# A change to a kernel

A Trainium2 kernel in raw Bass. Each change is traced through the code before it is run; then its result is given, and at the end why.

## The inputs

From the reference program:

~~~python
D_MODEL = 1024
BATCH = 1
SEQ = 256
DEPTH = 2
HEAD_DIM = 64
HGRN_WIDTH = D_MODEL // 4
HGRN_HEADS = HGRN_WIDTH // HEAD_DIM
HGRN_KEY_DIM = HEAD_DIM
HGRN_VAL_DIM = HEAD_DIM
HGRN_KEY_WIDTH = HGRN_HEADS * HGRN_KEY_DIM
HGRN_CHUNK = 64
ATTN_WIDTH = 3 * D_MODEL // 8
ATTN_HEADS = ATTN_WIDTH // HEAD_DIM
DILATED_PAIRS = ((128, 1), (512, 4), (2048, 16))
ATTN_BLOCK = 128
NUM_BUCKETS = 32
MAX_DISTANCE = 2048
SSM_WIDTH = D_MODEL - HGRN_WIDTH - ATTN_WIDTH
SSM_HEADS = SSM_WIDTH // HEAD_DIM
SSM_GROUPS = 2
SSM_STATE = 128
SSM_CONV = 4
SSM_CHUNK = 64
SSM_CONV_CH = SSM_WIDTH + 2 * SSM_GROUPS * SSM_STATE
MIX_WIDTH = HGRN_WIDTH + ATTN_WIDTH + SSM_WIDTH
IN_SIZES = (HGRN_KEY_WIDTH, HGRN_KEY_WIDTH, HGRN_WIDTH, HGRN_WIDTH, ATTN_WIDTH, ATTN_WIDTH, ATTN_WIDTH, SSM_WIDTH, SSM_CONV_CH, SSM_HEADS)
IN_COLS = 2 * HGRN_KEY_WIDTH + 2 * HGRN_WIDTH + 3 * ATTN_WIDTH + SSM_WIDTH + SSM_CONV_CH + SSM_HEADS
PEER_HEADS = 8
PEER_NKEYS = 128
PEER_DKEY = 128
def setup_inputs(seed=0):
    out = dict(first_inputs(seed))
    for name, value in second_inputs(seed + 1).items():
        if name != "x":
            out[name + "_2"] = value
    return out
def setup_inputs(seed=0):
    import zlib
    import numpy as np
    out = dict(_drawn_inputs(seed))
    spreads = {}
    factors = {'hgrn_norm_w': 5.056,
     'q_norm_w': 8.0,
     'k_norm_w': 8.0,
     'rel_bias': 2.783,
     'ssm_d': 4.402,
     'ffn_norm_w': 8.0,
     'ret_gn_2': 8.0,
     'sg_ln_2': 8.0,
     'norm_xa_2': 8.0,
     'norm_mem_2': 8.0,
     'norm_ffn_2': 3.745,
     'final_norm_2': 2.852}
    for name, (base, spread) in spreads.items():
        noise = np.random.default_rng([zlib.crc32(name.encode()), seed]).standard_normal(out[name].shape)
        drawn = base * np.exp(spread * noise) if base else spread * noise
        out[name] = jnp.asarray(drawn.astype(out[name].dtype))
    for name, factor in factors.items():
        out[name] = (out[name] * factor).astype(out[name].dtype)
    return out
~~~

## The kernel

This version passes the check below. Parts that the changes do not touch are left out, as marked.

~~~python
from collections import defaultdict
from contextlib import ExitStack, contextmanager
import numpy as np
import concourse.bass as bass
from concourse import mybir
ALU = mybir.AluOpType
ACT = mybir.ActivationFunctionType
AX = mybir.AxisListType
F32 = mybir.dt.float32
F32R = mybir.dt.float32r
U32 = mybir.dt.uint32
P = 128
T = 256
D = 1024
TT = T // P
KD = D // P
DEPTH = 2
# ... lines 18 to 30 left out
HC = PEER_HEADS * 2
CHUNK = 64
SPANS = [32, 16, 8, 4, 2, 1]
MASKED = [16, 8, 4, 2, 1]
TINY = 1e-36
# ... lines 36 to 47 stand in the diff
RET_HEADS, RET_V = 4, 128
D_FF = 2816
KF = D_FF // P
HYBRID_BLOCKS = [
    ("w_in", 0, KD, 0, 512), ("w_in", 0, KD, 512, 256), ("w_in", 0, KD, 768, 512), ("w_in", 0, KD, 1280, 512),
# ... lines 53 to 56 left out
HI_SLOTS, RAW_SLOTS, CHUNK_SIZE = 4, 8, 1024
# ... lines 58 to 103 left out
CHUNKS = second_chunks()
# ... lines 105 to 120 left out
N_COMMON = 3 * P + 16
# ... lines 122 to 124 left out
class Steps:
    def __init__(self, before=None):
        self.known = before
        self.marks, self.per, self.turns, self.semaphores = {}, {}, {}, {}
class Program:
    def __init__(self, engine, own_name, steps):
        self.e, self.own_name, self.steps = engine, own_name, steps
        self.path, self.counts, self.layer = [], defaultdict(int), None
    def count(self, name=None, stream=None):
        counted = stream or self.own_name
        self.counts[counted] += 1
        if name:
            name = self.named(name)
            assert name not in self.steps.marks, name
# ... lines 139 to 144 stand in the diff
        for l in range(n):
            self.layer = f"{name}{l}"
            yield l
        self.layer = None
    @contextmanager
    def loop(self, name, turns):
        name = self.named(name)
        base = self.counts
        self.steps.turns[name] = turns
        with self.e.Fori(0, turns) as i:
            self.path.append((name, i, base))
            self.counts = defaultdict(int)
            yield i
        for counted, n in self.counts.items():
            self.steps.per[name, counted] = n
            base[counted] += turns * n
        self.path.pop()
        self.counts = base
    def value(self, counted, loops, value, back=0):
        known = self.steps.known
        semaphore = self.steps.semaphores[counted]
        if known is None:
            return semaphore, 1
        mine = {name: i for name, i, _ in self.path}
        shared = [loop for loop, _ in loops if loop in mine]
        moving = []
        for loop, base in loops:
# ... lines 172 to 185 left out
    def at(self, name, back=0):
        if self.steps.known is None:
            return self.steps.semaphores["dma_start"], 1
        marks = self.steps.known.marks
        if self.named(name) in marks:
            return self.value(*marks[self.named(name)], back)
        last = [f"{name}@hybrid{DEPTH - 1}"]
        return self.value(*marks[next(k for k in (name, *last) if k in marks)], back)
    def mine(self, lag=0):
        loops = [(loop, base[self.own_name]) for loop, _, base in self.path]
        return self.value(self.own_name, loops, self.counts[self.own_name] - lag)
# ... lines 197 to 221 left out
        at = 2 * (T + P) + REL + n * P
# ... lines 223 to 226 left out
        at = h * (T + P)
# ... lines 228 to 230 left out
    at = 4 * (T + P)
# ... lines 232 to 237 left out
def build(nc, dram, out, steps):
    ctx = ExitStack()
    with ctx:
        def sb(name, shape, dt=F32):
            return ctx.enter_context(nc.sbuf_tensor(name, shape, dt))
        for name in ("vector", "scalar", "tensor", "pool", *(f"dma_w{n}" for n in range(RAW_SLOTS)), "dma_down0", "dma_down1", "dma_up0",
                     "dma_up1", "dma_start", "dma_const", "dma_params", "dma_bias_out", "dma_bias_in", "dma_out", "dma_spill"):
            steps.semaphores[name] = ctx.enter_context(nc.semaphore(name))
        X = sb("x_res", [P, TT, D])
        with nc.sbuf_tensor("h_t", [P, KD, T], F32) as HT:
            pass
        HT_LO = sb("h_t_lo", [P, KD, T], F32R)
        with nc.sbuf_tensor("ring_lo", [P, RAW_SLOTS, CHUNK_SIZE], F32R) as RAW_LO:
            pass
        RING = sb("ring", [P, 2, 4096])
        RAW = RING[:, :, :].rearrange("p a (b n) -> p (a b) n", n=CHUNK_SIZE)
        COMMON = sb("common_sb", [P, N_COMMON])
        with nc.sbuf_tensor("hot_second", [P, 2, GROUP, 2, 64], F32R) as HOT2:
# ... lines 256 to 258 left out
        LB = sb("lower", [P, 16])
        STAT = sb("stat", [P, 128])
        with nc.sbuf_tensor("one_hot", [P, 3072], F32) as ONE:
            pass
        with nc.sbuf_tensor("hot_first", [P, 2, GROUP, P], F32R) as HOT1, \
                nc.sbuf_tensor("hot_mask", [P, GROUP, 64], F32) as MASK:
            pass
        with ExitStack() as second:
            second.enter_context(nc.sbuf_tensor("before_ya", [P, 3 * 512], F32))
# ... lines 268 to 270 left out
        KEYS = sb("keys", [P, P])
        with nc.sbuf_tensor("arena", [P, 32768], F32) as ARENA:
            pass
        with ExitStack() as second:
            def over(name, shape, dt=F32R):
                return second.enter_context(nc.sbuf_tensor(name, shape, dt))
# ... lines 277 to 280 left out
            W_HI = over("w_hi", [P, HI_SLOTS, CHUNK_SIZE])
# ... lines 282 to 285 left out
        with nc.sbuf_tensor("out_hi", [P, OUT_SLOTS, D], F32R) as OUT_HI:
            pass
        with nc.sbuf_tensor("held_lo", [P, HELD, 512], F32R) as HELD_LO:
            pass
        DOWN_HI, DOWN_LO = sb("down_hi", [P, 2, 2 * D], F32R), sb("down_lo", [P, 2, 2 * D], F32R)
        UP_HI, UP_LO = sb("up_hi", [P, 2, 2 * D], F32R), sb("up_lo", [P, 2, 2 * D], F32R)
        with nc.sbuf_tensor("hk_t", [P, 2, T], F32) as HK, nc.sbuf_tensor("gate_parts", [P, T, 2], F32R) as PARTS, \
                nc.sbuf_tensor("held_hi", [P, 2, 512], F32R) as HELD_HI:
            pass
        HT_HI = sb("h_t_hi", [P, KD, T], F32R)
        PS = ctx.enter_context(nc.psum_tensor("ps", [P, 8, 512], F32))
# ... lines 297 to 324 left out
        (MIX, BIAS, DT, DC, CD, HANK, QKT, SUM, RISE, GRAM, CROSS, RESET), _ = carve(
            mix_at, TT * D, AT_HEADS * (T + P), 6 * T, T, TT * 64, AT_HEADS * T, 6 * T, 2 * T, 2 * T, 4 * T, 2 * T, 2 * T)
# ... lines 327 to 334 left out
        (PQ, SC, SC2, CAND, EQ, TOPV, TOPI, TOPF, BESTI, KI, KF_, BESTV, OFF), end = carve(
            after_scr, PEER_HEADS * T, TT * HC * P, HC * P, *[PEER_HEADS * 256] * 2, *[HC * TOPK] * 3, P,
            2 * P, 2 * P, TT * P, TT * P)
# ... lines 338 to 344 left out
        BESTV, OFF = (split(a, "p (t n) -> p t n", t=TT) for a in (BESTV, OFF))
# ... lines 346 to 349 left out
        G = split(ARENA[:, 0:GATES], "p (t n) -> p t n", t=T)
        (SPAR, _, MT, MK, MV, _, Z3, YA, QKVG, ZG, GT, MER, QKR, QKT2, DM, MEMW), _ = carve(
            after_scr, N_SPAR, KD * T, KD * T, KD * T, TT * D, HI_SLOTS * CHUNK_SIZE, N_Z3, 2 * T, TT * 1536,
            TT * 512, TT * 3 * D, TT * D, TT * 512, 4 * T, 4 * (T + P), DEPTH * KD)
# ... lines 354 to 357 left out
        ABC, RT, R = DM[:, 0:4 * T], SCR_[:, 2 * T:6 * T], QKR
# ... lines 359 to 362 left out
        QKVG, ZG, GT, QKR, R, VN, YC = (split(a, "p (t n) -> p t n", t=TT) for a in (QKVG, ZG, GT, QKR, R, VN, YC))
# ... lines 364 to 377 left out
        def weight_block(sp, blocks, tag, l, j):
# ... lines 379 to 381 left out
            for half in range(2):
                kk = k // 2
                first = half * kk
# ... lines 385 to 389 left out
        def peer_block(sp, which, b, slot, l, name=None):
            n = 2 * D
            if which == "down":
                ap = bass.AP(tensor=dram["peer_down"].tensor, offset=l * (NKEYS * NKEYS * D) + b * (2 * P * D),
                             ap=[[D, P], [P * D, 2], [1, D]])
                view = RING[:, slot, 0:n].rearrange("p (j n) -> p j n", j=2)
            else:
                ap = bass.AP(tensor=dram["peer_up"].tensor, offset=l * (NKEYS * NKEYS * D) + b * (2 * D),
                             ap=[[NKEYS * D, P], [1, n]])
                view = RING[:, slot, n:2 * n]
            sp.e.dma_start(view, ap).then_inc(*sp.count(name, f"dma_{which}{slot}"))
        def gate_group(n):
            return ARENA[:, n * GROUP * 64:(n + 1) * GROUP * 64].rearrange("p (j n) -> p j n", j=GROUP)
        def gate_sums(name, n):
            bank = GATE_BANKS[name][n % 2]
# ... lines 405 to 410 stand in the diff
            return (2 * SPLIT.index(b) + j) % OUT_SLOTS
        def out_slot_free(b, j):
            n = 2 * SPLIT.index(b) + j
            if n < OUT_SLOTS:
                return f"out_mm{2 * n + 1}1"
            return f"out_mm{SPLIT[(n - OUT_SLOTS) // 2]}{(n - OUT_SLOTS) % 2}"
        def held_slot(b):
            return HELD_HI[:, SPLIT.index(b) % 2, :]
        def up_raw(b, j):
            return RING[:, b % 2, (2 + j) * D:(3 + j) * D]
# ... lines 421 to 466 left out
        def product(pe, tag, blocks, j, kind, src, bank, free=(), first=True, last=True):
            _, _, k, _, w = blocks[j]
# ... lines 469 to 487 left out
        def block_pieces(block):
            _, _, _, c0, w = block
            n = TT * w // 256 if c0 < 2560 else -(-w // P)
            return [(i, i == n - 1) for i in range(n)]
        def product_piece(pe, blocks, j, kind, n):
            _, _, k, _, w = blocks[j]
# ... lines 494 to 504 left out
        def hybrid_pool(p):
            for l in p.layers("hybrid", DEPTH):
                p.e.wait_ge(*p.at("hybrid_start"))
                p.e.wait_ge(*p.mine())
                p.e.tensor_tensor(LB[:, 15:16], COMMON[:, 0:1], COMMON[:, 0:1], ALU.add).then_inc(*p.count())
# ... lines 510 to 523 left out
        def hybrid_scalar(a, l):
# ... lines 525 to 532 left out
            for t in range(TT):
                a.e.activation(HV[:, t, :], PS[:, 2 + t, 0:HG_W], ACT.Copy).then_inc(*a.count("h1_ev" if t else None))
            a.e.wait_ge(*a.at("sum"))
            a.e.activation(RISE, SUM, ACT.Exp).then_inc(*a.count())
            a.e.wait_ge(*a.at("fall64"))
            a.e.activation(W64, W64, ACT.Exp, scale=-1.0).then_inc(*a.count("decay64"))
# ... lines 539 to 544 left out
            def tokens_out(j):
                _, _, _, c0, w = HYBRID_BLOCKS[j]
# ... lines 547 to 569 left out
            for s in (0, 64):
                a.e.activation(grams[s:s + 32, :, :, s + 32:s + 64],
                               PS[s:s + 32, 6:8, :].rearrange("p i (n t) -> p i n t", t=P)[:, :, :, s + 32:s + 64],
                               ACT.Copy).then_inc(*a.count("merge32" if s else None))
# ... lines 574 to 585 left out
            a.e.activation(DT[0:SS_HEADS, 0, :], PS[0:SS_HEADS, 3, T:2 * T], ACT.Copy).then_inc(*a.count("h5_ev"))
            a.e.wait_ge(*a.at("dt_neg"))
            a.e.activation(DT[0:SS_HEADS, 3, :], DT[0:SS_HEADS, 2, :], ACT.Exp).then_inc(*a.count())
            a.e.wait_ge(*a.mine())
            a.e.activation(DT[0:SS_HEADS, 3, :], DT[0:SS_HEADS, 3, :], ACT.Ln, bias=1.0).then_inc(*a.count())
            a.e.activation(STAT[0:SS_HEADS, 56:57], hpar("a_log")[0:SS_HEADS], ACT.Exp).then_inc(*a.count("dt_log"))
# ... lines 592 to 598 left out
            for n in range(5):
                a.e.wait_ge(*a.at(f"pt{n}"))
                w = min(4, 18 - 4 * n) * P
                a.e.activation(PT.rearrange("p h k t -> p (h k t)")[:, n * 512:n * 512 + w], PS[:, 4 + n % 4, 0:w],
                               ACT.Copy).then_inc(*a.count(f"pt{n}_ev"))
# ... lines 604 to 612 left out
            a.e.activation(SCORE, SCORE, ACT.Exp).then_inc(*a.count("dec_exp"))
# ... lines 614 to 616 left out
            for j in (10, 11):
                a.e.wait_ge(*a.at(f"h{j}_mm"))
                for b in range(2):
                    h = 4 * (j - 10) + 2 * b
                    a.e.activation(PQ[:, h:h + 2, :].rearrange("p h t -> p (h t)"), PS[:, 2 * (j % 2) + b, :],
                                   ACT.Copy).then_inc(*a.count(f"h{j}_ev" if b else None))
            for t in range(TT):
                a.e.wait_ge(*a.at(f"key_mm{t}"))
                for b in range(4):
# ... lines 626 to 648 stand in the diff
                a.e.activation(to[:, slot, :], raw(which, slot), ACT.Copy).then_inc(*a.count(name))
            def up_high(b, j):
                a.e.wait_ge(*a.at(f"up_in{b}{j}"))
                a.e.wait_ge(*a.at(out_slot_free(b, j)))
                a.e.activation(OUT_HI[:, out_slot(b, j), :], up_raw(b, j), ACT.Copy).then_inc(*a.count(f"up_hi{b}{j}"))
# ... lines 654 to 660 stand in the diff
                if b:
                    for n in GROUPS_OF[b - 1]:
# ... lines 663 to 676 stand in the diff
                a.e.activation(GELU[:, b, :], PS[:, 4 + b, :], ACT.Gelu_apprx_tanh).then_inc(*a.count(name))
            def coef_high(b, name):
                a.e.activation(COEF_HI[:, b, :], GELU[:, b, :], ACT.Copy).then_inc(*a.count(name))
            a.e.wait_ge(*a.at("act_in_first"))
            a.e.wait_ge(*a.at(f"outb_gate{GROUPS_OF_TOKENS - 1}"))
            with a.loop("peer", BLOCKS // 4 - 1):
                a.e.wait_ge(*a.at("act_in0", back=1))
                a.e.wait_ge(*a.at("coef_lo0", back=1))
                gelu(0, "gelu0")
                a.e.wait_ge(*a.at("down0"))
                high("down", 0, "down_hi0")
                a.e.wait_ge(*a.at("coef0"))
                a.e.wait_ge(*a.at("out0", back=1))
                coef_high(0, "coef_hi0")
                a.e.wait_ge(*a.at("up1", back=1))
                a.e.wait_ge(*a.at("out1", back=1))
                high("up", 1, "up_hi1")
                a.e.wait_ge(*a.at("act_in1"))
                a.e.wait_ge(*a.at("coef_lo1", back=1))
# ... lines 696 to 699 left out
                a.e.wait_ge(*a.at("out1", back=1))
# ... lines 701 to 718 left out
        def hybrid_tensor(pe, l):
# ... lines 720 to 877 left out
            for t in range(TT):
                for h in range(PEER_HEADS):
                    for c in range(2):
                        r = 64 * c
                        m = pe.e.matmul(PS[:, 4 * t + 2 * c + h // 4, (h % 4) * P:(h % 4 + 1) * P],
                                        PQ[r:r + 64, h, t * P:(t + 1) * P], KEYS[r:r + 64, :], start=True, stop=True)
                m.then_inc(*pe.count(f"key_mm{t}"))
            def act_half(b, bank, j):
                for kc in range(KD):
                    m = pe.e.matmul(PS[:, bank, j * T:(j + 1) * T],
# ... lines 888 to 899 stand in the diff
                if n >= 2:
                    pe.e.wait_ge(*pe.at(f"{name}_low{n - 2}"))
                for j in range(GROUP):
                    at = j % 4 * P
# ... lines 904 to 935 stand in the diff
                        pe.e.wait_ge(*pe.at(f"held_lo{b}"))
                        pe.e.wait_ge(*pe.at(f"up_lo{b}{j}"))
                        for t in range(TT):
                            o = slice(j * T + t * P, j * T + (t + 1) * P)
                            hi, lo = held_slot(b)[:, o], HELD_LO[:, b, o]
                            for half in range(2):
                                c = slice(half * 512, (half + 1) * 512)
                                w_hi, w_lo = OUT_HI[:, out_slot(b, j), c], RAW_LO[:, 4 * (b % 2) + 2 + j, c]
                                for x, w in ((hi, w_hi), (hi, w_lo), (lo, w_hi)):
# ... lines 945 to 953 stand in the diff
            def act_in_parts(b):
                for j in range(2):
                    for kc in range(KD):
                        o = slice(j * D + kc * P, j * D + (kc + 1) * P)
                        passes = ((DOWN_HI, HT_HI), (DOWN_HI, HT_LO), (DOWN_LO, HT_HI))
# ... lines 959 to 962 left out
            def out_of_parts(b, last=False):
                for j in range(2):
                    for t in range(TT):
                        for half in range(2):
                            o = slice(j * D + half * 512, j * D + (half + 1) * 512)
                            c = slice(j * T + t * P, j * T + (t + 1) * P)
                            passes = ((COEF_HI, UP_HI), (COEF_HI, UP_LO), (COEF_LO, UP_HI))
                            for n, (x, w) in enumerate(passes):
                                m = pe.e.matmul(PS[:, 2 * t + half, :], x[:, b, c], w[:, b, o], start=False,
                                                stop=last and j == 1 and n == 2, skip_group_check=True)
# ... lines 973 to 978 stand in the diff
                pe.e.wait_ge(*pe.at("down_lo1", back=1))
                pe.e.wait_ge(*pe.at("gelu1", back=1))
                act_in_parts(1).then_inc(*pe.count("act_in1"))
                pe.e.wait_ge(*pe.at("up_lo0", back=1))
# ... lines 983 to 999 left out
        def hybrid_vector(v, l):
# ... lines 1001 to 1014 left out
            v.e.tensor_copy(STAT[:, 0:2], LB[:, l * 2 + 10:l * 2 + 12]).then_inc(*v.count())
# ... lines 1016 to 1050 left out
            for b in range(3):
                v.e.tensor_tensor(BIAS1[:, 2 * b:2 * b + 2, :],
                                  PS[:, 4 + b, :].rearrange("p (h s) -> p h s", h=2),
                                  PHASE[:, 0:T].unsqueeze(1).broadcast_to([P, 2, T]), ALU.add).then_inc(*v.count())
# ... lines 1055 to 1081 left out
            for n, span in enumerate(MASKED + [0]):
# ... lines 1083 to 1087 left out
                v.e.tensor_copy(LB[:, 14:15], COMMON[:, 0:1]).then_inc(*v.count())
# ... lines 1089 to 1222 left out
            turn_vector(v, "mx", HT, KD, hpar("mix_norm"))
            add_to_x(v, "h", HYBRID_BLOCKS, (8, 9))
            v.e.wait_ge(*v.mine())
            norm_vector(v, "n2", X)
            turn_vector(v, "n2", HT, KD, hpar("ffn_norm"))
# ... lines 1228 to 1237 stand in the diff
                    return ap.unsqueeze(2).broadcast_to([P, GROUP, w])
                if n >= 2:
                    v.e.wait_ge(*v.at(f"{name}_gate{n - 2}"))
                v.e.tensor_tensor(HOT1[:, n % 2, :, :], IOTA.unsqueeze(1).broadcast_to([P, GROUP, P]),
                                  each(HK[:, 0, at:at + GROUP], P), ALU.is_equal).then_inc(*v.count())
                v.e.wait_ge(*v.mine(1))
                v.e.tensor_tensor(MASK[:, :, :], IOTA[:, half * 64:(half + 1) * 64].unsqueeze(1).broadcast_to([P, GROUP, 64]),
                                  each(HK[:, 1, at:at + GROUP], 64), ALU.is_equal).then_inc(*v.count())
                v.e.wait_ge(*v.mine())
                v.e.tensor_tensor(HOT2[:, n % 2, :, :, :], MASK[:, :, :].unsqueeze(2).broadcast_to([P, GROUP, 2, 64]),
                                  PARTS[:, at:at + GROUP, :].bitcast(F32).unsqueeze(3).broadcast_to([P, GROUP, 2, 64]),
# ... lines 1249 to 1252 left out
                    .then_inc(*v.count(f"{name}_low{n}"))
            for n in range(GROUPS_OF_TOKENS + 2):
                if n < GROUPS_OF_TOKENS:
                    hot("gate", n, 0)
# ... lines 1257 to 1272 stand in the diff
                    v.e.wait_ge(*v.at(f"held_hi{b + 1}"))
                    v.e.tensor_tensor(HELD_LO[:, b + 1, :], act_of(b + 1), held_slot(b + 1).bitcast(F32),
                                      ALU.subtract).then_inc(*v.count(f"held_lo{b + 1}"))
                if b:
                    for n in GROUPS_OF[b - 1]:
                        gates_low("outb", n)
                if b + 1 < HELD:
                    for n in GROUPS_OF[b + 1]:
# ... lines 1281 to 1299 stand in the diff
                    .then_inc(*v.count(name))
            def coef_low(b, name):
                v.e.tensor_tensor(COEF_LO[:, b, :], GELU[:, b, :], COEF_HI[:, b, :].bitcast(F32), ALU.subtract) \
                    .then_inc(*v.count(name))
            with v.loop("peer", BLOCKS // 4 - 1) as i:
# ... lines 1305 to 1335 left out
        def top_keys(v, t):
            S = SC[:, t, :, :]
            v.e.wait_ge(*v.at(f"key_ev{t}"))
            def best(scores, spare, values, index, n):
                v.e.wait_ge(*v.mine())
                v.e.tensor_copy(LB[:, 14:15], COMMON[:, 0:1]).then_inc(*v.count())
# ... lines 1342 to 1344 left out
                v.e.tensor_copy(LB[:, 14:15], COMMON[:, 0:1]).then_inc(*v.count())
# ... lines 1346 to 1350 left out
                v.e.tensor_copy(LB[:, 14:15], COMMON[:, 0:1]).then_inc(*v.count())
# ... lines 1352 to 1354 left out
                v.e.tensor_copy(LB[:, 14:15], COMMON[:, 0:1]).then_inc(*v.count())
# ... lines 1356 to 1370 left out
            v.e.tensor_tensor(OFF[:, t, :].rearrange("p (h k) -> p h k", h=PEER_HEADS), BV,
                              BV[:, :, 0:1].broadcast_to([P, PEER_HEADS, TOPK]), ALU.subtract) \
                .then_inc(*v.count("best_off" if t else None))
# ... lines 1374 to 1387 left out
        def choice_gates(v):
            v.e.wait_ge(*v.at("best_exp"))
# ... lines 1390 to 1414 left out
        def load_chunk(sp, g):
            _, src, l, k0, k, c0, w = CHUNKS[g]
# ... lines 1417 to 1423 left out
        def split_scalar(a, g):
# ... lines 1425 to 1427 left out
            a.e.activation(W_HI[:, g % HI_SLOTS, :], RAW[:, g % RAW_SLOTS, :], ACT.Copy).then_inc(*a.count(f"c{g}_hi"))
        def split_vector(v, g):
            v.e.wait_ge(*v.at(f"c{g}_hi"))
            v.e.tensor_tensor(RAW_LO[:, g % RAW_SLOTS, :], RAW[:, g % RAW_SLOTS, :],
                              W_HI[:, g % HI_SLOTS, :].bitcast(F32), ALU.subtract).then_inc(*v.count(f"c{g}_lo"))
# ... lines 1433 to 1471 left out
        def norm_low(v, tag, banks, weight):
# ... lines 1473 to 1478 left out
            def low(t, half):
                o = (slice(None), slice(4 * half, 4 * half + 4), slice(t * P, (t + 1) * P))
                v.e.wait_ge(*v.at(f"{tag}_h{t}{half}"))
                v.e.tensor_tensor(HT_LO[o], HT[o], HT_HI[o].bitcast(F32), ALU.subtract) \
                    .then_inc(*v.count(f"{tag}_l{t}{half}"))
# ... lines 1484 to 1510 left out
        def second_pool(p):
# ... lines 1512 to 1515 left out
            def after(name):
                p.e.wait_ge(*p.at(name))
                p.e.wait_ge(*p.mine())
                p.e.tensor_tensor(LB[:, 15:16], COMMON[:, 0:1], COMMON[:, 0:1], ALU.add).then_inc(*p.count())
# ... lines 1520 to 1537 left out
        def second_scalar(a):
# ... lines 1539 to 1556 left out
            def mem_high(l, ready):
                for t, half in PIECES:
                    o = (slice(None), slice(4 * half, 4 * half + 4), slice(t * P, (t + 1) * P))
                    a.e.wait_ge(*a.at(ready(t, half)))
                    a.e.activation(MT_HI[o], MT[o], ACT.Copy).then_inc(*a.count(f"mt{l}_h{t}{half}"))
            for l in range(DEPTH):
# ... lines 1563 to 1590 left out
                for j in MIXED:
# ... lines 1592 to 1603 left out
                    if j == 13:
                        a.e.wait_ge(*a.at(f"conv{l}"))
                        a.e.activation(YA_HI[:, :, :], YA, ACT.Copy).then_inc(*a.count(f"ya{l}_hi"))
                    if j == 14:
                        upto(l, "s", 13, 3)
                        for t in range(TT):
                            o = (slice(None), slice(0, 4), slice(t * P, (t + 1) * P))
                            a.e.wait_ge(*a.at(f"rr{l}_m{t}"))
                            a.e.activation(BRANCH_HI[o], RT[o], ACT.Copy).then_inc(*a.count(f"rr{l}_h{t}"))
# ... lines 1613 to 1706 left out
        def second_tensor(pe):
            HEAD_IN = (HT_HI, HT_LO)
            def channels(key, bank, x=HEAD_IN, free=()):
# ... lines 1710 to 1713 left out
                hi, lo = chunk_view(g, 256, W_HI[:, g % HI_SLOTS, :]), chunk_view(g, 256, RAW_LO[:, g % RAW_SLOTS, :])
# ... lines 1715 to 1721 left out
            def tokens(key, bank, k0, first, last, x=HEAD_IN, free=()):
# ... lines 1723 to 1726 left out
                hi, lo = chunk_view(g, 512, W_HI[:, g % HI_SLOTS, :]), chunk_view(g, 512, RAW_LO[:, g % RAW_SLOTS, :])
# ... lines 1728 to 1945 left out
        def branch(pe, l, tag, half, n, bank, first, last, x, free):
# ... lines 1947 to 1950 left out
            hi, lo = chunk_view(g, 512, W_HI[:, g % HI_SLOTS, :]), chunk_view(g, 512, RAW_LO[:, g % RAW_SLOTS, :])
# ... lines 1952 to 1958 left out
        def second_vector(v):
# ... lines 1960 to 1968 left out
            def center(tag, src, dst, n, at):
# ... lines 1970 to 1972 left out
                v.e.tensor_copy(LB[:, 14:15], COMMON[:, 0:1]).then_inc(*v.count())
# ... lines 1974 to 1984 left out
                for i in range(n):
                    v.e.tensor_scalar(dst(i), src(i), MER[:, 0, 640 + 2 * i:641 + 2 * i],
                                      STAT[:, sd + i:sd + i + 1], ALU.subtract, ALU.mult).then_inc(*v.count())
# ... lines 1988 to 2012 left out
            for l in range(DEPTH):
# ... lines 2014 to 2044 left out
                v.e.tensor_tensor(WSM, spar("sg_w").rearrange("p (g n) -> p g n", g=4),
                                  tri.unsqueeze(1).broadcast_to([P, 4, P]), ALU.mult).then_inc(*v.count())
# ... lines 2047 to 2070 left out
                for t in range(TT):
                    v.e.wait_ge(*v.at(f"rq{l}_t{t}"))
                    v.e.tensor_copy(QKT2[:, :, t * P:(t + 1) * P], PS[:, 4 + t, :].rearrange("p (k n) -> p k n", k=4)) \
                        .then_inc(*v.count(f"rq{l}_{t}"))
# ... lines 2075 to 2109 left out
                for t in range(TT):
                    o = (slice(None), slice(0, 4), slice(t * P, (t + 1) * P))
                    v.e.wait_ge(*v.at(f"rr{l}_h{t}"))
                    v.e.tensor_tensor(BRANCH_LO[:, 2:6, t * P:(t + 1) * P], RT[o], BRANCH_HI[o].bitcast(F32),
                                      ALU.subtract).then_inc(*v.count(f"rr{l}_l{t}"))
# ... lines 2115 to 2134 left out
                def merged_low(half, *key):
                    upto(l, *key)
                    for t in range(TT):
                        o = (slice(None), slice(4 * half, 4 * half + 4), slice(t * P, (t + 1) * P))
                        v.e.wait_ge(*v.at(f"mg{l}_h{t}{half}"))
                        v.e.tensor_tensor(HT_LO[o], PS[:, MERGE_BANKS[half] + t, :].rearrange("p (k n) -> p k n", k=4),
                                          HT_HI[o].bitcast(F32), ALU.subtract).then_inc(*v.count(f"mg{l}_l{t}{half}"))
# ... lines 2142 to 2213 left out
        def _(eng):
# ... lines 2215 to 2217 left out
            eng.dma_start(COMMON[:, :], dram["common"]).then_inc(*sp.count(None, "dma_start"))
# ... lines 2219 to 2221 left out
            eng.dma_start(LB[:, 0:4], dram["lower_bounds"]).then_inc(*sp.count("start_in", "dma_start"))
            for l in sp.layers("hybrid", DEPTH):
                sp.e.wait_ge(*sp.at("hybrid_start"))
                for j in range(len(HYBRID_BLOCKS)):
                    weight_block(sp, HYBRID_BLOCKS, "h", l, j)
                    if j == 0:
                        sp.e.wait_ge(*sp.at("bias_mm"))
                        sp.e.dma_start(PHASE[:, 0:N_HYBRID_CONST], dram["hybrid_const"]) \
                            .then_inc(*sp.count("phase_in", "dma_const"))
# ... lines 2231 to 2245 stand in the diff
                        ap = bass.AP(tensor=dram["peer_up"].tensor, offset=l * (NKEYS * NKEYS * D) + b * (2 * D) + j * D,
                                     ap=[[NKEYS * D, P], [1, D]])
                        sp.e.dma_start(up_raw(b, j), ap).then_inc(*sp.count(f"up_in{b}{j}", f"dma_w{2 + 2 * (b % 2) + j}"))
                for b in range(2):
                    sp.e.wait_ge(*sp.at(f"out_mm{HELD - 2 + b}1"))
                    peer_block(sp, "up", HELD + b, b, l, f"up_first{b}")
                sp.e.wait_ge(*sp.at("down_lo_first0"))
                with sp.loop("peer", BLOCKS // 4 - 1) as i:
                    for b in range(2):
                        sp.e.wait_ge(*sp.at(f"down_lo{b}", back=1))
                        peer_block(sp, "down", i * 2 + (BLOCKS // 2 + 2 + b), b, l, f"down{b}")
                    sp.e.wait_ge(*sp.at("up_lo0", back=1))
# ... lines 2258 to 2266 left out
        def _(eng):
            p = Program(eng, "pool", steps)
            p.e.wait_ge(*p.at("start_in"))
            p.e.tensor_tensor(LB[:, 15:16], COMMON[:, 0:1], COMMON[:, 0:1], ALU.add).then_inc(*p.count())
# ... lines 2271 to 2275 left out
        def _(eng):
            a = Program(eng, "scalar", steps)
            a.e.wait_ge(*a.at("lower_off"))
            eng.activation(LB[:, 6:10], LB[:, 6:10], ACT.Exp).then_inc(*a.count("lower_exp"))
# ... lines 2280 to 2289 left out
        def _(eng):
# ... lines 2291 to 2299 left out
        def _(eng):
            v = Program(eng, "vector", steps)
            v.e.wait_ge(*v.at("start_in"))
            raw = LB[:, 0:4].rearrange("p (l c) -> p l c", l=DEPTH)
            off = LB[:, 6:10].rearrange("p (l c) -> p l c", l=DEPTH)
            eng.tensor_tensor(LB[:, 4:6], LB[:, 0:2], LB[:, 2:4], ALU.max).then_inc(*v.count())
# ... lines 2306 to 2309 left out
            eng.tensor_tensor(LB[:, 4:6], LB[:, 6:8], LB[:, 8:10], ALU.add).then_inc(*v.count())
            v.e.wait_ge(*v.mine())
            eng.reciprocal(LB[:, 4:6], LB[:, 4:6]).then_inc(*v.count())
# ... lines 2313 to 2316 left out
            eng.tensor_tensor(LB[:, 10:12], LB[:, 6:8], LB[:, 6:8], ALU.subtract).then_inc(*v.count())
            eng.tensor_tensor(LB[:, 12:14], LB[:, 6:8], LB[:, 8:10], ALU.add).then_inc(*v.count())
            v.e.wait_ge(*v.mine())
            eng.tensor_tensor(LB[:, 12:14], LB[:, 12:14], LB[:, 6:8], ALU.subtract).then_inc(*v.count())
# ... lines 2321 to 2363 left out
def kernel(**inputs):
# ... lines 2365 to 2373 left out
    counts = Steps()
# ... lines 2375 to 2378 left out
~~~

## The check

Each version is built for the chip and then run in the instruction-level simulator with its race detector on. The run must end, and the outputs must be finite and agree with the reference within bounds. A version can fail by a data race, a semaphore race, a deadlock, NaN or inf, wrong values, a read of memory that it has not written, or a refusal by the build. The simulator fills memory that was never written with NaN and refuses most reads of bytes that still belong to an earlier tile.

## Change 1, to the kernel above

~~~diff
--- before.py
+++ after.py
@@ -36,12 +36,13 @@
 BLOCKS = NKEYS // 2
 GROUP = 8
 GROUPS_OF_TOKENS = T // GROUP
-GATE_BANKS = {"gate": (6, 2), "outb": (6, 4)}
+GATE_BANKS = {"gate": (6, 2), "outb": (4, 6)}
 GATES = T * NKEYS // 2
 HELD = BLOCKS // 2
 WHOLE = [*range(7), 10, 14, 18, 22, 26, 30, 31]
 SPLIT = [b for b in range(HELD) if b not in WHOLE]
 OUT_SLOTS = 3
+FOLDS = [(0, 1), (1, 1)] + [(n, 2) for n in range(2, HELD, 2)]
 GROUPS_AT = [0] * 5 + [2 if b in WHOLE[7:-2] else 1 for b in range(5, HELD)]
 GROUPS_OF = [range(sum(GROUPS_AT[:b]), sum(GROUPS_AT[:b + 1])) for b in range(HELD)]
 IN2 = 3 * 256 + 2 * 256 + 2 * 512 + 512 + 3 * D
@@ -139,6 +140,9 @@
             self.steps.marks[name] = (counted, [(loop, base[counted]) for loop, _, base in self.path],
                                       self.counts[counted])
         return self.steps.semaphores[counted], 16 if stream else 1
+    def mark(self, name):
+        self.steps.marks[self.named(name)] = (self.own_name, [(loop, base[self.own_name]) for loop, _, base in self.path],
+                                              self.counts[self.own_name])
     def named(self, name):
         return f"{name}@{self.layer}" if self.layer else name
     def layers(self, name, n):
@@ -405,6 +409,8 @@
             return PS[:, bank:bank + 2, :].rearrange("p b (j i n) -> p (b j) i n", i=2, n=64)
         def raw(which, slot):
             return RING[:, slot, 0:2 * D] if which == "down" else RING[:, slot, 2 * D:4 * D]
+        def act_bank(b):
+            return b if b < 2 else 4 + b % 2
         def act_of(b):
             return ARENA[:, GATES + 512 * b:GATES + 512 * (b + 1)]
         def out_slot(b, j):
@@ -626,23 +632,21 @@
                     to = SC[:, t, :, :].rearrange("p (h c) n -> p h c n", c=2)[:, 4 * (b % 2):4 * (b % 2) + 4, b // 2, :]
                     a.e.activation(to, PS[:, 4 * t + b, :].rearrange("p (h n) -> p h n", h=4), ACT.Copy) \
                         .then_inc(*a.count(f"key_ev{t}" if b == 3 else None))
-            with a.loop("lead", BLOCKS // 8) as i:
-                for b in range(2):
-                    a.e.wait_ge(*a.at(f"lead_mm{b}"))
-                    a.e.activation(ARENA[:, bass.ds(i * 1024 + (GATES + 512 * b), 512)], PS[:, 4 + b, :],
-                                   ACT.Gelu_apprx_tanh).then_inc(*a.count(f"lead_act{b}"))
-            a.e.wait_ge(*a.at("best_off"))
-            a.e.activation(BESTV, OFF, ACT.Exp).then_inc(*a.count("best_exp"))
+            def act_out(b):
+                a.e.wait_ge(*a.at(f"act_mm{b}"))
+                a.e.activation(act_of(b), PS[:, act_bank(b), :], ACT.Gelu_apprx_tanh).then_inc(*a.count(f"act_ev{b}"))
+            for b in range(HELD // 2):
+                act_out(b)
+                if b == HELD // 2 - 3:
+                    a.e.wait_ge(*a.at("best_off"))
+                    a.e.activation(BESTV, OFF, ACT.Exp).then_inc(*a.count("best_exp"))
             def gates_out(name, n):
                 a.e.wait_ge(*a.at(f"{name}_gate{n}"))
                 a.e.activation(gate_group(n), gate_sums(name, n)[:, :, 0, :], ACT.Copy) \
                     .then_inc(*a.count(f"{name}_high{n}"))
             for i in range(BLOCKS // 4):
                 gates_out("gate", 2 * i)
-                a.e.wait_ge(*a.at(f"gate_mm{i}"))
-                at = GATES + 512 * (16 + i)
-                a.e.activation(ARENA[:, at:at + 512], PS[:, 4 + i % 2, :], ACT.Gelu_apprx_tanh) \
-                    .then_inc(*a.count(f"gate_act{i}"))
+                act_out(HELD // 2 + i)
                 gates_out("gate", 2 * i + 1)
             def high(which, slot, name):
                 to = DOWN_HI if which == "down" else UP_HI
@@ -654,7 +658,7 @@
             for b in range(HELD):
                 if b + 1 in SPLIT:
                     up_high(b + 1, 0)
-                    a.e.wait_ge(*a.at(f"fold{(b + 1) // 2}"))
+                    a.e.wait_ge(*a.at(f"fold{b + 1}"))
                     if b + 1 >= SPLIT[2]:
                         a.e.wait_ge(*a.at(f"out_mm{SPLIT[SPLIT.index(b + 1) - 2]}1"))
                     a.e.activation(held_slot(b + 1), act_of(b + 1), ACT.Copy).then_inc(*a.count(f"held_hi{b + 1}"))
@@ -663,14 +667,16 @@
                         gates_out("outb", n)
                 if b + 1 in SPLIT:
                     up_high(b + 1, 1)
+                if b == HELD - 2:
+                    a.e.wait_ge(*a.at(f"out_mm{SPLIT[-1]}1"))
+                    for slot in range(2):
+                        a.e.wait_ge(*a.at(f"down_in{HELD + slot}"))
+                        high("down", slot, f"down_hi_first{slot}")
+                if b == HELD - 1:
+                    a.e.wait_ge(*a.at(f"outb_hot{GROUPS_OF_TOKENS - 1}"))
+                    a.e.activation(HT_HI[:, :, :], HT[:, :, :], ACT.Copy).then_inc(*a.count("ht_hi"))
             for n in GROUPS_OF[HELD - 1]:
                 gates_out("outb", n)
-            a.e.wait_ge(*a.at(f"out_mm{SPLIT[-1]}1"))
-            for b in range(2):
-                a.e.wait_ge(*a.at(f"gate_in{BLOCKS // 4 - 2 + b}"))
-                high("down", b, f"down_hi_first{b}")
-            a.e.wait_ge(*a.at(f"outb_hot{GROUPS_OF_TOKENS - 1}"))
-            a.e.activation(HT_HI[:, :, :], HT[:, :, :], ACT.Copy).then_inc(*a.count("ht_hi"))
             a.e.wait_ge(*a.at("up_first0"))
             high("up", 0, "up_hi_first")
             def gelu(b, name):
@@ -888,12 +894,12 @@
                                     RING[:, b, j * D + kc * P:j * D + (kc + 1) * P], HT[:, kc, :],
                                     start=kc == 0, stop=kc == KD - 1)
                 return m
-            def out_half(b, coefficients, j):
+            def out_half(b, coefficients, j, first):
                 for t in range(TT):
                     for half in range(2):
                         at = 2 * D + j * D + half * 512
                         m = pe.e.matmul(PS[:, 2 * t + half, :], coefficients[:, t * P:(t + 1) * P],
-                                        RING[:, b, at:at + 512], start=False, stop=False, skip_group_check=True)
+                                        RING[:, b, at:at + 512], start=first, stop=False, skip_group_check=True)
                 return m
             def gates(name, n):
                 pe.e.wait_ge(*pe.at(f"{name}_hot{n}"))
@@ -904,32 +910,28 @@
                     m = pe.e.matmul(PS[:, GATE_BANKS[name][n % 2] + j // 4, at:at + P], HOT1[:, n % 2, j, :],
                                     HOT2[:, n % 2, j, :, :].rearrange("p i n -> p (i n)"), start=True, stop=True)
                 m.then_inc(*pe.count(f"{name}_gate{n}"))
-            with pe.loop("lead", BLOCKS // 8):
-                pe.e.wait_ge(*pe.at("key_ev1"))
-                for b in range(2):
-                    pe.e.wait_ge(*pe.at(f"lead_in{b}", back=1))
-                    pe.e.wait_ge(*pe.at(f"lead_act{b}", back=1))
-                    act_half(b, 4 + b, 0)
-                    act_half(b, 4 + b, 1).then_inc(*pe.count(f"lead_mm{b}"))
+            def act_block(b, *groups):
+                pe.e.wait_ge(*pe.at(f"down_in{b}"))
+                pe.e.wait_ge(*pe.at("key_ev0" if b < 2 else "key_ev1" if b < 4 else f"act_ev{b - 2}"))
+                for j in range(2):
+                    m = act_half(b % 2, act_bank(b), j)
+                    if j == 1:
+                        m.then_inc(*pe.count(f"act_mm{b}"))
+                    for n in groups[j:j + 1]:
+                        gates("gate", n)
+            for b in range(HELD // 2):
+                act_block(b)
+            for b in range(2):
+                pe.e.wait_ge(*pe.at(f"act_ev{b}"))
             pe.e.wait_ge(*pe.at("hkr"))
             for t in range(TT):
                 for c in range(3):
                     m = pe.e.transpose(PS[:, t, c * P:(c + 1) * P], HKR[:, t, c, :], IDENT)
                 m.then_inc(*pe.count(f"hk_t{t}"))
             for i in range(BLOCKS // 4):
-                b = i % 2
-                pe.e.wait_ge(*pe.at(f"gate_in{i - 2}" if i >= 2 else f"lead_in{b}"))
-                pe.e.wait_ge(*pe.at(f"gate_act{i - 2}" if i >= 2 else f"lead_act{b}"))
-                act_half(b, 4 + b, 0)
-                gates("gate", 2 * i)
-                act_half(b, 4 + b, 1).then_inc(*pe.count(f"gate_mm{i}"))
-                gates("gate", 2 * i + 1)
-            pe.e.wait_ge(*pe.at("zero"))
+                act_block(HELD // 2 + i, 2 * i, 2 * i + 1)
             pe.e.wait_ge(*pe.at(f"gate_low{GROUPS_OF_TOKENS - 1}"))
             pe.e.wait_ge(*pe.at("hk_read"))
-            for b in range(4):
-                m = pe.e.matmul(PS[:, b, :], KEYS[:, :], KEYS[:, :].unsqueeze(1).broadcast_to([P, 4, P]), start=True, stop=False,
-                                skip_group_check=True)
             for b in range(HELD):
                 for j in range(2):
                     if b in SPLIT:
@@ -945,9 +947,9 @@
                                     m = pe.e.matmul(PS[:, 2 * t + half, :], x, w, start=False, stop=False,
                                                     skip_group_check=True)
                     else:
-                        pe.e.wait_ge(*pe.at(f"fold{b // 2}"))
+                        pe.e.wait_ge(*pe.at(f"fold{b}"))
                         pe.e.wait_ge(*pe.at(f"up_in{b}{j}" if b >= 2 else f"up_in{b}"))
-                        m = out_half(b % 2, act_of(b)[:, j * T:(j + 1) * T], j)
+                        m = out_half(b % 2, act_of(b)[:, j * T:(j + 1) * T], j, b == 0 and j == 0)
                     m.then_inc(*pe.count(f"out_mm{b}{j}"))
                 for n in GROUPS_OF[b]:
                     gates("outb", n)
@@ -973,6 +975,7 @@
                 return m
             pe.e.wait_ge(*pe.at("down_lo_first1"))
             pe.e.wait_ge(*pe.at("ht_lo"))
+            pe.e.wait_ge(*pe.at(f"outb_low{GROUPS_OF_TOKENS - 2}"))
             act_in_parts(0).then_inc(*pe.count("act_in_first"))
             with pe.loop("peer", BLOCKS // 4 - 1):
                 pe.e.wait_ge(*pe.at("up_lo_first"))
@@ -1228,10 +1231,6 @@
             for t in range(TT):
                 top_keys(v, t)
             choice_gates(v)
-            v.e.wait_ge(*v.at("key_mm1"))
-            v.e.memset(KEYS[:, :], 0.0).then_inc(*v.count("zero"))
-            v.e.wait_ge(*v.mine())
-            v.e.tensor_copy(LB[:, 14:15], COMMON[:, 0:1]).then_inc(*v.count())
             def hot(name, n, half):
                 at = n * GROUP
                 def each(ap, w):
@@ -1257,16 +1256,22 @@
                 if n >= 2:
                     gates_low("gate", n - 2)
             v.e.wait_ge(*v.mine())
-            for n in range(HELD // 2):
-                act = ARENA[:, GATES + 1024 * n:GATES + 1024 * (n + 1)].rearrange("p (j t) -> p j t", t=T)
-                v.e.tensor_tensor(act, act, G[:, :, 4 * n:4 * (n + 1)].rearrange("p t j -> p j t"), ALU.mult) \
+            for n, w in FOLDS:
+                act = ARENA[:, GATES + 512 * n:GATES + 512 * (n + w)].rearrange("p (j t) -> p j t", t=T)
+                v.e.tensor_tensor(act, act, G[:, :, 2 * n:2 * (n + w)].rearrange("p t j -> p j t"), ALU.mult) \
                     .then_inc(*v.count(f"fold{n}"))
+                for k in range(1, w):
+                    v.mark(f"fold{n + k}")
             v.e.wait_ge(*v.mine())
             def up_low(b, j):
                 v.e.wait_ge(*v.at(f"up_hi{b}{j}"))
                 v.e.tensor_tensor(RAW_LO[:, 4 * (b % 2) + 2 + j, :], up_raw(b, j),
                                   OUT_HI[:, out_slot(b, j), :].bitcast(F32), ALU.subtract) \
                     .then_inc(*v.count(f"up_lo{b}{j}"))
+            def low(which, slot, name):
+                hi, lo = (DOWN_HI, DOWN_LO) if which == "down" else (UP_HI, UP_LO)
+                v.e.tensor_tensor(lo[:, slot, :], raw(which, slot), hi[:, slot, :].bitcast(F32), ALU.subtract) \
+                    .then_inc(*v.count(name))
             for b in range(HELD):
                 if b + 1 in SPLIT:
                     up_low(b + 1, 0)
@@ -1281,19 +1286,19 @@
                         hot("outb", n, 1)
                 if b + 1 in SPLIT:
                     up_low(b + 1, 1)
+                if b == HELD - 2:
+                    for slot in range(2):
+                        v.e.wait_ge(*v.at(f"down_hi_first{slot}"))
+                        low("down", slot, f"down_lo_first{slot}")
+                if b == HELD - 1:
+                    v.e.wait_ge(*v.at("ht_hi"))
+                    v.e.tensor_tensor(HT_LO[:, :, :], HT[:, :, :], HT_HI[:, :, :].bitcast(F32), ALU.subtract) \
+                        .then_inc(*v.count("ht_lo"))
             for n in GROUPS_OF[HELD - 1]:
                 gates_low("outb", n)
-            def low(which, slot, name):
-                hi, lo = (DOWN_HI, DOWN_LO) if which == "down" else (UP_HI, UP_LO)
-                v.e.tensor_tensor(lo[:, slot, :], raw(which, slot), hi[:, slot, :].bitcast(F32), ALU.subtract) \
-                    .then_inc(*v.count(name))
-            for b in range(2):
-                v.e.wait_ge(*v.at(f"down_hi_first{b}"))
-                low("down", b, f"down_lo_first{b}")
-            v.e.wait_ge(*v.at("ht_hi"))
-            v.e.tensor_tensor(HT_LO[:, :, :], HT[:, :, :], HT_HI[:, :, :].bitcast(F32), ALU.subtract).then_inc(*v.count("ht_lo"))
             v.e.wait_ge(*v.at("up_hi_first"))
             low("up", 0, "up_lo_first")
+            v.e.wait_ge(*v.at(f"outb_low{GROUPS_OF_TOKENS - 1}"))
             def coef(b, n2, name):
                 act = GELU[:, b, :].rearrange("p (j t) -> p j t", j=2)
                 v.e.tensor_tensor(act, act, G[:, :, bass.ds(n2, 2)].rearrange("p t j -> p j t"), ALU.mult) \
@@ -2231,15 +2236,11 @@
                 n = len(HYBRID_BLOCKS)
                 for b in range(2):
                     sp.e.wait_ge(*sp.at(f"h{n - 2 + b}_mm"))
-                    peer_block(sp, "down", b, b, l)
+                    peer_block(sp, "down", b, b, l, f"down_in{b}")
                     peer_block(sp, "up", b, b, l, f"up_in{b}")
-                with sp.loop("lead", BLOCKS // 8) as i:
-                    for b in range(2):
-                        sp.e.wait_ge(*sp.at(f"lead_mm{b}"))
-                        peer_block(sp, "down", i * 2 + (2 + b), b, l, f"lead_in{b}")
-                for i in range(BLOCKS // 4):
-                    sp.e.wait_ge(*sp.at(f"gate_mm{i}"))
-                    peer_block(sp, "down", 18 + i, i % 2, l, f"gate_in{i}")
+                for b in range(2, HELD + 2):
+                    sp.e.wait_ge(*sp.at(f"act_mm{b - 2}"))
+                    peer_block(sp, "down", b, b % 2, l, f"down_in{b}")
                 for b in range(2, HELD):
                     for j in range(2):
                         sp.e.wait_ge(*sp.at(f"out_mm{b - 2}{j}"))
~~~

### Trace

1. The diff, in order.
 - Constants: `GATE_BANKS["outb"]` goes from (6, 4) to (4, 6); `FOLDS` is new. `Steps.marks` gains a writer, `mark`.
 - `act_bank(b)`: PSUM banks 0, 1, then 4, 5.
 - Scalar: the `lead` loop and the `gate_act` evictions become `act_out(b)`, b = 0..31; `best_off`/`best_exp` move to after b = 13. Waits become `fold{b+1}`. `down_hi_first` and `ht_hi` move into the HELD loop (b = 30 and 31).
 - Tensor: `act_block` replaces the lead and gate loops. The zero matmul on banks 0..3 goes, and `out_half` takes `first`. There are waits on `act_ev0`, `act_ev1` and `outb_low30`.
 - Vector: the `KEYS` memset goes, with its wait and a dummy copy. The folds are resized. `down_lo_first` and `ht_lo` move into the loop, and a wait on `outb_low31` is added.
 - Sync: one Python loop loads down blocks 2..33 as `down_in{b}`.

2. Sizes. `GATES = T * NKEYS // 2` = 16384, BLOCKS = 64, HELD = 32, and there are 32 groups. `act_of(31)` ends at 16384 + 512·32 = 32768, the arena's end. The old lead loop covered blocks 0..15 and the gate loop 16..31, so the addresses are unchanged.

3. Down loads. `peer_block` b uses slot b % 2 after `act_mm{b-2}`. Trips: b = 2 waits `act_mm0`, b = 18 waits `act_mm16`, b = 33 waits `act_mm31`. `act_mm` is on the last matmul of j = 1, and the Trainium skill's TensorE page says matmuls complete in program order, so both halves have been read. Could two DMAs share `dma_down0` in flight? Block b−2 had landed before its `act_mm`, since `act_block` waits `down_in{b-2}`. One is in flight per semaphore. `down_in32` and `down_in33`, awaited by scalar, exist.

4. Banks in `act_block`. Key scores use banks 0..3 for t = 0 and 4..7 for t = 1. Blocks 0, 1 write banks 0, 1 after `key_ev0`, while scalar may still read 4..7: the banks differ. Blocks 2, 3 write 4, 5 after `key_ev1`. Block 4 writes bank 4 after `act_ev2`; block 31 writes bank 5 after `act_ev29`. The transposes into banks 0, 1 follow `act_ev0` and `act_ev1`. Gate groups take 6–7 and 2–3, drained by the `key_ev` reads. No conflict.

5. Does the moved `best_off` wait lock? Scalar stops after `act_out(13)`. The tensor queue can run to block 15, which needs `act_ev13`, then waits `hkr`. Vector's `top_keys` needs only `key_ev{t}`, so `best_off` arrives and `best_exp` follows. Scalar then drains 14 and 15. Block 16 waits `act_ev14`, whose matmul is already issued. In the gate phase tensor gives half 0, gate 2i, half 1, gate 2i+1, matching scalar's `gates_out`, `act_out`, `gates_out`. No cycle.

6. Dropping the zero matmul. Who starts banks 0..3? Block 0 is in `WHOLE`, so it calls `out_half(..., b == 0 and j == 0)`. That issues four matmuls, t, half in {0, 1}, one to each of banks 0..3, 128 partitions by 512 columns, with start. The PSUM page says such a matmul clears the whole bank over the quadrants written and overwrites; here that is every element. j = 1 and all later ones have start False and add. Starts in the `outb` groups touch banks 4..7 only. The `gate_low31` and `hk_read` waits still precede it, so banks 2–3 and 0–1 have been read.

7. Folds. `FOLDS` is (0,1), (1,1), (2,2), ..., (30,2), covering 0..31. For w = 1, 512 columns give 2 by T against `G[:, :, 2n:2n+2]`; for w = 2, 1024 columns give 4 by T. `mark(f"fold{n + k}")` is called after the count, so fold3 carries fold2's value. Tensor waits `fold{b}`, scalar `fold{b+1}`: all names exist. Do the folds see act block 31? `act_ev31` precedes `gate_high31` in scalar's queue; the waits inside `gates_low` are left out, but its position after the high part is unchanged.

8. The swapped outb banks. Even groups take 4–5, odd 6–7. Group 0 enters banks 4–5 after `gate_low31`, behind the scalar's block 30 and 31 evictions. Group 30 uses 4–5, group 31 uses 6–7. `act_in_parts(0)` writes act values into bank 4, the one gelu(0) reads as `PS[:, 4 + b, :]`, and now waits `outb_low30`. Bank 5 is covered by the same wait. Group 31 may still be in 6–7: other banks.

9. Moved down splits. `OUT_HI` and `HELD_LO` are freed before `DOWN_HI` is allocated, so the four split buffers (64 KiB) overlie `HELD_LO`. Is `HELD_LO` or `OUT_HI` still read at b = 30? SPLIT ends at 29; scalar waits `out_mm291`, behind every split product. `DOWN_LO` waits `down_hi_first`, which inherits that.

10. Moved `ht_hi`. `HT_HI` (8 KiB) overlies `HK` 2 KiB, `PARTS` 2 KiB and `HELD_HI` 4 KiB. It waits `outb_hot31`, issued by vector at b = 30, and follows `out_mm291`. `HT_LO` overlies `HT`, read last by block 31, long finished, and it waits `ht_hi`. Both closed.

11. Locks at the tail. Vector b = 30: low 29, hot 31 (needs `outb_gate29`), then waits `down_hi_first`, which needs `out_mm291`. Tensor reaches that before gate 29. Gate 30 needs low 28 (vector b = 29); gate 31 needs low 29 and hot 31, both before the vector's new stop. Vector b = 31: low 30, `ht_hi`; scalar b = 31 does high 30 first, then `ht_hi` after hot 31. No cycle.

12. Waits with `back=1` at the first peer turn resolve at or below the loop's base count. The first splits now lie further before that base, so such a wait covers them at least as well. `up_lo_first` stays last and is awaited by name. `coef` reads `G` after the new `outb_low31` wait.

13. The removed vector block. It held `v.e.wait_ge(*v.mine())` before the first `hot`. `hot("gate", 0, 0)` starts with a tensor_tensor reading `HK`, with no wait before it when n < 2. The VectorE page says a same-engine read after write needs a semaphore. Is the `HK` write otherwise awaited? It lies in `choice_gates`, whose ending is left out. `PARTS` is read behind `v.mine()` inside `hot`, so only `HK` is exposed. If the low parts are formed from the high parts after an own wait whose count includes the `HK` copy, that copy is covered; the printed lines do not decide this. No printed line shows a race.

14. Removed names: no printed line still uses `lead_*`, `gate_mm`, `gate_act`, `gate_in` or `zero`.

15. Weighing: banks, loads, start flags, aliases and queue orders close. The riskiest new access in printed code is `act_in_parts(0)` into bank 4, closed by the `outb_low{GROUPS_OF_TOKENS - 2}` wait. The open point is `HK` in step 13, where a data race would be the failure. The forecast is a pass, with that reservation.

Verdict before the run: it passes the check (chance of passing: 69 in 100).

### Result

The version passed the check. It also gave the right result on a Trainium2 chip.

## Why change 1 passed

A near version failed with a data race:

~~~text
RaceCondition: Single-core race (core 0)
READ(arena) without proper synchronization with prior op WRITE(arena) which is DVE instruction #795, but this READ is only synchronized with DVE instructions through #794.
Prior Instruction I-17471 : DVE TensorTensor wait:S[scalar]>=241 out=[dt.float32@arena_set+15872:[[32768, 128], [1, 512]]] in=[dt.float32@ps_set+3136:[[4096, 128], [128, 8], [1, 64]], dt.float32@arena_set+15872:[[32768, 128], [1, 512]]] op=AluOpType.add  update:S[vector]++1
[cut]
~~~

From that version to this one:

~~~diff
--- before.py
+++ after.py
@@ -1299,4 +1299,5 @@
             v.e.wait_ge(*v.at("up_hi_first"))
             low("up", 0, "up_lo_first")
+            v.e.wait_ge(*v.at(f"outb_low{GROUPS_OF_TOKENS - 1}"))
             def coef(b, n2, name):
                 act = GELU[:, b, :].rearrange("p (j t) -> p j t", j=2)
~~~

Vector's arena read in `coef` must follow the last `outb` low part. In the kernel before, that order came for free: vector issued `gates_low("outb", n)` before `ht_lo`, and tensor waits `ht_lo` before `act_in_first`. Reaching the later count of the vector semaphore covered the earlier addition.

The change moves `ht_lo` ahead of the last `gates_low`, so the chain `ht_lo`, `act_in_first`, `gelu0` no longer includes it. The line `v.e.wait_ge(*v.at(f"outb_low{GROUPS_OF_TOKENS - 1}"))` before `def coef` restores the order.

The near version lacks only that line. Its message names a write at `arena_set+15872`, which is 31·512, so group 31. Its input `ps_set+3136` is 6·512 + 64, the second 64 of each 128 columns in the pair that starts at bank 6, where `(4, 6)` puts odd groups. Synchronisation reached #794, likely `ht_lo`, one short of #795. The reader is not named in the cut message; it is likely the first `coef`, which reads `G` over all token groups.

The rule comes from the message, with the VectorE page's warning behind it: a same-engine read after write on VectorE needs a wait or an explicit drain. Whether a chip would misread without the line is not run; the version with it gave the right result on a chip.

The trace in hindsight. The forecast was right. Step 12 touched the deciding place: "`coef` reads `G` after the new `outb_low31` wait". It did not show that the moved `ht_lo` had carried that order, and step 15 ranked the bank 4 access as riskier.

Step 10 is false in "read last by block 31": `ht_hi` and `ht_lo` also read `HT` later. Its conclusion stands, since `ht_lo` waits `ht_hi` and follows block 31.

Steps 5, 8 and 12 lean on left-out lines: the rest of `top_keys`, the bank in `act_in_parts`, and the `back` arithmetic in `value`. Step 13 left `HK` open; the simulator's detector found no race there, and the pass leaves the chip's ordering as not proved by itself.

To carry over. When an instruction whose semaphore mark others wait on is moved ahead of a write on the same engine, list each later reader that relied on that mark to cover the write, and check that a wait or an explicit drain still covers the write.
